# A change to a kernel

A Trainium2 kernel in raw Bass. Each change is traced through the code before it is run; then its result is given, and at the end why.

## The inputs

From the reference program:

~~~python
D_MODEL = 1024
BATCH = 1
SEQ = 512
DEPTH = 2
N_A_LAYERS = DEPTH // 2
N_B_LAYERS = DEPTH - N_A_LAYERS
D_FF = 2816
RMS_EPS = 1e-6
RWKV_HEAD_DIM = 64
RWKV_HEADS = D_MODEL // RWKV_HEAD_DIM
D_DECAY_LORA = 64
D_AAA_LORA = 64
D_MV_LORA = 32
D_GATE_LORA = 64
GN_EPS = 64e-5
DIL_GROUPS = ((128, 1), (512, 4), (2048, 16))
N_GROUPS = len(DIL_GROUPS)
ATTN_HEAD_DIM = 64
ATTN_HEADS = D_MODEL // ATTN_HEAD_DIM
Q_WIDTH = N_GROUPS * ATTN_HEADS * ATTN_HEAD_DIM
NEG_INF = -1e30
kernel_name = "rwkv7_yoco_dilated_macaron"
_drawn_inputs = setup_inputs
def setup_inputs(seed: int = 0) -> dict:
    key = jax.random.key(seed)
    ks = iter(jax.random.split(key, 40))
    f32 = jnp.float32
    D, F, NA, NB = D_MODEL, D_FF, N_A_LAYERS, N_B_LAYERS
    H, N = RWKV_HEADS, RWKV_HEAD_DIM
    def nrm(shape, scale):
        return jax.random.normal(next(ks), shape, f32) * scale
    def gain(shape):
        return 1.0 + nrm(shape, 0.02)
    def unif(shape, lo, hi):
        return jax.random.uniform(next(ks), shape, f32, lo, hi)
    return {
        "x": nrm((BATCH, SEQ, D), 1.0),
        "ffn_norm": gain((DEPTH, 2, D)),
        "ffn_w_in": nrm((DEPTH, 2, D, 2 * F), D ** -0.5),
        "ffn_w_out": nrm((DEPTH, 2, F, D), F ** -0.5),
        "mix_norm": gain((DEPTH, D)),
        "rwkv_mu": unif((NA, 6, D), 0.0, 1.0),
        "rwkv_w_rkv": nrm((NA, 3, D, D), D ** -0.5),
        "rwkv_w0": unif((NA, D), -5.0, -1.0),
        "rwkv_w1": nrm((NA, D, D_DECAY_LORA), D ** -0.5),
        "rwkv_w2": nrm((NA, D_DECAY_LORA, D), 0.1 * D_DECAY_LORA ** -0.5),
        "rwkv_a0": nrm((NA, D), 0.1),
        "rwkv_a1": nrm((NA, D, D_AAA_LORA), D ** -0.5),
        "rwkv_a2": nrm((NA, D_AAA_LORA, D), 0.5 * D_AAA_LORA ** -0.5),
        "rwkv_v0": 1.0 + nrm((NA - 1, D), 0.1),
        "rwkv_v1": nrm((NA - 1, D, D_MV_LORA), D ** -0.5),
        "rwkv_v2": nrm((NA - 1, D_MV_LORA, D), 0.5 * D_MV_LORA ** -0.5),
        "rwkv_g1": nrm((NA, D, D_GATE_LORA), D ** -0.5),
        "rwkv_g2": nrm((NA, D_GATE_LORA, D), D_GATE_LORA ** -0.5),
        "rwkv_k_k": 0.85 + nrm((NA, D), 0.05),
        "rwkv_k_a": 1.0 + nrm((NA, D), 0.05),
        "rwkv_r_k": nrm((NA, H, N), 0.1),
        "rwkv_ln_w": gain((NA, D)),
        "rwkv_ln_b": nrm((NA, D), 0.02),
        "rwkv_w_o": nrm((NA, D, D), D ** -0.5),
        "kv_norm": gain((D,)),
        "w_kv": nrm((D, 2 * Q_WIDTH), D ** -0.5),
        "k_norm": gain((N_GROUPS, ATTN_HEAD_DIM)),
        "attn_w_q": nrm((NB, D, Q_WIDTH), D ** -0.5),
        "q_norm": gain((NB, N_GROUPS, ATTN_HEAD_DIM)),
        "attn_w_o": nrm((NB, ATTN_HEADS * ATTN_HEAD_DIM, D), (ATTN_HEADS * ATTN_HEAD_DIM) ** -0.5),
    }
def setup_inputs(seed=0):
    import zlib
    import numpy as np
    out = dict(_drawn_inputs(seed))
    spreads = {}
    factors = {'ffn_norm': 3.323,
     'mix_norm': 2.884,
     'rwkv_w1': 8.0,
     'rwkv_w2': 8.0,
     'rwkv_k_k': 3.06,
     'rwkv_ln_w': 5.329,
     'rwkv_ln_b': 5.223,
     'kv_norm': 8.0,
     'k_norm': 8.0,
     'q_norm': 8.0}
    for name, (base, spread) in spreads.items():
        noise = np.random.default_rng([zlib.crc32(name.encode()), seed]).standard_normal(out[name].shape)
        drawn = base * np.exp(spread * noise) if base else spread * noise
        out[name] = __import__('jax').numpy.asarray(drawn.astype(out[name].dtype))
    for name, factor in factors.items():
        out[name] = (out[name] * factor).astype(out[name].dtype)
    return out
~~~

## The kernel

This version passes the check below. Parts that the changes do not touch are left out, as marked.

~~~python
from contextlib import ExitStack
import numpy as np
import concourse.bass as bass
from concourse import mybir
F32 = mybir.dt.float32
F32R = mybir.dt.float32r
ALU = mybir.AluOpType
ACT = mybir.ActivationFunctionType
AX = mybir.AxisListType
BF16 = mybir.dt.bfloat16
NEG = -1e30
P = 128
SLOTS = 4
LEAD = SLOTS - 1
# ... lines 15 to 33 left out
def rwkv_steps(pairs, chunks):
    order = []
    for entry in ORDER.split():
        place, n = entry.split(".")
        at = max(place.find("+"), place.find("-"))
# ... lines 39 to 56 left out
def build(nc, a, out, lo=0, upto=99):
    x_in = a["x"]
    _, T, D = x_in.shape
    KT = D // P
    FF = a["ffn_w_out"].shape[2]
    FT = FF // P
# ... lines 63 to 69 left out
    with ctx:
# ... lines 71 to 84 left out
        x, w_hi, ident, ones, par, stat, umask, lmask, ident2, head_ind = tensors(
# ... lines 86 to 88 left out
        (w_raw,) = tensors(ctx, w_raw=((SLOTS, CHUNK), F32))
# ... lines 90 to 93 left out
        (w_lo,) = tensors(ctx, w_lo=((SLOTS, CHUNK), F32R))
# ... lines 95 to 99 left out
        with ExitStack() as c:
# ... lines 101 to 111 left out
            wt_lo, wt_hi, gate, up, part = tensors(
                c, wt_lo=((SLOTS, 3, 2, P), F32R), wt_hi=((SLOTS, 3, 2, P), F32R), gate=((2, T), F32), up=((2, T), F32),
# ... lines 114 to 116 left out
        with ExitStack() as c:
            with ExitStack() as c1:
                lora_wa, lora_g, _, h, mixed, mix_hi, mix_lo, k_sq = tensors(
                    c1, lora_wa=((2, KT, P), F32), lora_g=((KT, P), F32), c1_gap=((32,), F32), h=((KT, T + 1), F32), mixed=((4, T), F32),
# ... lines 121 to 223 left out
        w_lo_ready = sem("w_lo_ready")
# ... lines 225 to 243 left out
        wt_step, wt_ready, wt_lo_ready, sums_step, normed_hi_ready, normed_lo_ready, product_done, snapshot = [sem(n) for n in (
            "wt_step", "wt_ready", "wt_lo_ready", "sums_step", "normed_hi_ready", "normed_lo_ready", "product_done", "snapshot")]
# ... lines 246 to 261 left out
             "attn_const", "negmax_ready", "scores_done", "p_ready", "pv_done", "converted", "merged",
             "exps_ready", "w_spread", "weighted", "o_hi_ready", "o_lo_ready", "spread_source", "picked_done")]
        u_copied = [sem(f"u_copied{f}") for f in range(2)]
        turn_done = [sem(f"turn_done{i}") for i in range(2)]
        turn_read = [sem(f"turn_read{i}") for i in range(2)]
        def plus(const, i, step):
            return const if i is None else i * step + const
        def load_chunk(sp, c, halves, i=None, step=0):
            s = c % SLOTS
            if i is not None or c >= SLOTS:
                sp.wait_ge(w_lo_ready, plus(c - SLOTS + 1, i, step))
            for h, (src, place) in enumerate(halves):
                sp.dma_start(place(w_raw[:, s, :]), src).then_inc(w_landed[s][h], 16)
        def row_halves(src):
            return [(src[:, h * 512:(h + 1) * 512], lambda slot, h=h: slot[:, h * 512:(h + 1) * 512])
                    for h in range(2)]
        def column_halves(srcs):
            return [(src, lambda slot, h=h: slot.rearrange("p (kt n) -> p kt n", kt=2)[:, :, h * 256:(h + 1) * 256])
                    for h, src in enumerate(srcs)]
        def split_hi(act, c, i=None, step=0):
            s = c % SLOTS
            for h in range(2):
                act.wait_ge(w_landed[s][h], plus((c // SLOTS + 1) * 16, i, step * 16 // SLOTS))
            if i is not None or c >= SLOTS:
                act.wait_ge(w_used, plus(c - SLOTS + 1, i, step))
            act.activation(w_hi[:, s, :], w_raw[:, s, :], ACT.Copy).then_inc(w_hi_ready, 1)
        def split_lo(pool, c, i=None, step=0):
            s = c % SLOTS
            pool.wait_ge(w_hi_ready, plus(c + 1, i, step))
            pool.tensor_tensor(w_lo[:, s, :], w_raw[:, s, :], w_hi[:, s, :].bitcast(F32),
                               ALU.subtract).then_inc(w_lo_ready, 1)
        def split_hi_run(act, c, n):
            if n >= 2 * SLOTS:
                with act.Fori(0, n // SLOTS) as i:
# ... lines 296 to 300 left out
        def split_lo_run(pool, c, n):
            if n >= 2 * SLOTS:
                with pool.Fori(0, n // SLOTS) as i:
                    for u in range(SLOTS):
                        split_lo(pool, c + u, i, SLOTS)
                c, n = c + n // SLOTS * SLOTS, n % SLOTS
            for u in range(n):
                split_lo(pool, c + u)
        def products(pe, o, s, w0, x_hi, x_lo, start, stop):
            hi, lo = w_hi[:, s, w0:w0 + P], w_lo[:, s, w0:w0 + P]
# ... lines 311 to 313 left out
        def products_turned(pe, o, s, w0, x_hi, x_lo, start, stop):
            hi, lo = w_hi[:, s, w0:w0 + 512], w_lo[:, s, w0:w0 + 512]
# ... lines 316 to 320 left out
        def update_dve(dve, ph):
# ... lines 322 to 338 left out
            def low(i):
                m = ph["order"][i]
                dve.wait_ge(xg_hi_ready, KT * p + i + 1)
                dve.scalar_tensor_tensor(xg_lo[:, m], x[:, m], col(ph["gain"], m), xg_hi[:, m].bitcast(F32),
                                         ALU.mult, ALU.subtract).then_inc(xg_lo_ready, 1)
# ... lines 344 to 371 left out
        def update_act(act, ph, first=0, end=KT):
            u, p, st = ph["x"], ph["prep"], ph["stat"]
            for i in range(first, end):
# ... lines 375 to 384 left out
                if u == 0 and i % 2 == 1 and i < 2 * LEAD - 2:
# ... lines 386 to 388 left out
        def mean_square_pe(pe, ph, b):
# ... lines 390 to 392 left out
            ts = slice(b * P, (b + 1) * P) if b < TB else slice(b - TB, T, TB)
# ... lines 394 to 437 left out
        PLAIN = 2
        TILES = FT - 2 * PLAIN
        WT_CHUNKS = 2 * TILES
        AHEAD = 6
        NORMED_STEPS = KT + 4
        C11, C21, C12, P5 = range(4)
        P1_DONE, P5_DONE, P6_DONE, P2_DONE, P7_DONE = range(1, 6)
        first, second = slice(0, HT), slice(HT, T)
        def seven_bank(n, m):
            return bank[4 * (n % 2) + m][:, 0:HT]
        def hid_at(f):
            return f - AHEAD if f >= AHEAD else f + FT - AHEAD
        def seven_start(ph):
            return ph["c0"] + PLAIN * G_CHUNKS
        def out_start(ph):
            return seven_start(ph) + WT_CHUNKS
        def ffn_load(sp, ph):
            n, c0 = ph["n"], ph["c0"]
            w_in = a["ffn_w_in"][n // 2, n % 2].rearrange("(kt p) (h n) -> p kt h n", p=P, h=2)
            w_out = a["ffn_w_out"][n // 2, n % 2]
            def group(g, js=range(G_CHUNKS)):
                for j in js:
                    load_chunk(sp, c0 + g * G_CHUNKS + j, column_halves([
                        w_in[:, 2 * j:2 * j + 2, h, g * 256:(g + 1) * 256] for h in range(2)]))
# ... lines 462 to 465 left out
            if ph["update"] is None:
                for gi in range(len(KV_GROUPS) - 2, len(KV_GROUPS)):
                    store_group(sp, plan[KV_PHASE - lo], gi)
            for g in range(1, PLAIN):
                group(g)
            cs, c1 = seven_start(ph), out_start(ph)
            with sp.Fori(0, TILES // 2) as i:
                for u in range(2):
                    for j in range(2):
                        load_chunk(sp, cs + 2 * u + j, [
                            (w_in[:, 4 * j:4 * j + 4, h, bass.ds((i * 2 + (u + 2 * PLAIN)) * P, P)],
                             lambda slot, h=h: slot.rearrange("p (kt g n) -> p kt g n", kt=4, g=2)[:, :, h, :])
                            for h in range(2)], i, SLOTS)
            for k in range(SLOTS):
                load_chunk(sp, c1 + k, row_halves(w_out[(k + AHEAD) * P:(k + AHEAD + 1) * P, :]))
            with sp.Fori(0, 3) as i:
                for u in range(SLOTS):
                    load_chunk(sp, c1 + SLOTS + u, row_halves(
                        w_out[bass.ds(i * (SLOTS * P) + (SLOTS + AHEAD + u) * P, P), :]), i, SLOTS)
            for k in range(4 * SLOTS, FT):
                f = (k + AHEAD) % FT
                load_chunk(sp, c1 + k, row_halves(w_out[f * P:(f + 1) * P, :]))
        def weight_blocks(s):
            raw = w_raw[:, s, :].rearrange("p (a b g n) -> p a b g n", a=2, b=2, g=2)
            return raw[:, :, 0, 0, :], raw[:, :, 0, 1, :], raw[:, :, 1, 0, :], raw[:, :, 1, 1, :]
        def weight_sums(dve, ph, q, i=None):
            c, at = seven_start(ph) + q, ph["nth"] * WT_CHUNKS + q
            s = c % SLOTS
            for h in range(2):
                dve.wait_ge(w_landed[s][h], plus((c // SLOTS + 1) * 16, i, 16))
            dve.wait_ge(w_used, plus(c - SLOTS + 1, i, SLOTS))
            b11, b12, b21, b22 = weight_blocks(s)
            t1, t2, t4 = (wt[:, s, n] for n in range(3))
            dve.tensor_tensor(t1, b12, b11, ALU.subtract).then_inc(wt_step, 1)
            dve.wait_ge(wt_step, plus(2 * at + 1, i, 2 * SLOTS))
            dve.tensor_tensor(t2, b22, t1, ALU.subtract).then_inc(wt_step, 1)
            dve.tensor_tensor(b12, b22, b12, ALU.subtract)
            dve.wait_ge(wt_step, plus(2 * at + 2, i, 2 * SLOTS))
            dve.tensor_tensor(t4, b21, t2, ALU.subtract).then_inc(wt_ready, 1)
        def weight_sums_lo(dve, ph, q, i=None):
            c = seven_start(ph) + q
# ... lines 507 to 512 stand in the diff
            act.wait_ge(wt_ready, plus(at + 1, i, SLOTS))
            act.wait_ge(w_used, plus(c - SLOTS + 1, i, SLOTS))
            act.activation(wt_hi[:, s], wt[:, s], ACT.Copy)
            act.activation(w_hi[:, s, :], w_raw[:, s, :], ACT.Copy).then_inc(w_hi_ready, 1)
        def normed_dve(dve, ph):
# ... lines 518 to 522 left out
            at = NORMED_STEPS * ph["nth"] + KT
            dve.wait_ge(sums_step, at)
            dve.tensor_tensor(s1, a21, a22, ALU.add).then_inc(sums_step, 1)
            dve.tensor_tensor(a21, a11, a21, ALU.subtract).then_inc(sums_step, 1)
            dve.wait_ge(sums_step, at + 1)
            dve.tensor_tensor(s2, s1, a11, ALU.subtract).then_inc(sums_step, 1)
            dve.wait_ge(sums_step, at + 3)
            dve.tensor_tensor(s4, a12, s2, ALU.subtract).then_inc(sums_step, 1)
        def normed_halves(t):
            return [t[:, 2 * h:2 * h + 2, e] for e in (1, 0) for h in range(2)]
        def normed_his(act, ph, part_of):
            places = list(zip(normed_halves(xa_hi), normed_halves(xa))) + [(xs_hi[:, n], xs[:, n]) for n in range(3)]
            act.wait_ge(sums_step, NORMED_STEPS * ph["nth"] + NORMED_STEPS)
            for dst, src in places[part_of]:
                act.activation(dst, src, ACT.Copy).then_inc(normed_hi_ready, 1)
        def normed_lo_dve(dve, ph):
            for n, (dst, src, hi) in enumerate(zip(normed_halves(xa_lo), normed_halves(xa), normed_halves(xa_hi))):
                dve.wait_ge(normed_hi_ready, 7 * ph["nth"] + n + 1)
                dve.tensor_tensor(dst, src, hi.bitcast(F32), ALU.subtract).then_inc(normed_lo_ready, 1)
        def normed_lo_pool(pool, ph):
            pool.wait_ge(sums_step, NORMED_STEPS * ph["nth"] + NORMED_STEPS)
            for n in range(3):
                pool.wait_ge(normed_hi_ready, 7 * ph["nth"] + 5 + n)
                pool.tensor_tensor(xs_lo[:, n], xs[:, n], xs_hi[:, n].bitcast(F32), ALU.subtract).then_inc(normed_lo_ready, 1)
        def hid_slot(k):
            return (hid_first[:, 0, k], hid_first[:, 1, k]) if k < 2 else (hid_hl[:, 0, (k - 2) % SLOTS], hid_hl[:, 1, (k - 2) % SLOTS])
        def hid_source(k, i=None):
            return hid[:, k] if i is None else hid[:, bass.ds(plus(k, i, SLOTS), 1), :].rearrange("p a t -> p (a t)")
        def hid_high(act, ph, k, i=None):
            base, c1 = ph["nth"] * FT, out_start(ph)
            act.wait_ge(hid_done, base + min(k + AHEAD + 1, FT) if k < AHEAD else base + FT)
            if k >= 2:
                act.wait_ge(w_used, plus(c1 + max(k - SLOTS + 1, 0) if k >= AHEAD else c1, i, SLOTS))
            act.activation(hid_slot(k)[0], hid_source(k, i), ACT.Copy).then_inc(hid_hi_ready, 1)
        def hid_low(dve, ph, k, i=None):
            base = ph["nth"] * FT
            hi, low = hid_slot(k)
            dve.wait_ge(hid_hi_ready, plus(base + k + 1, i, SLOTS))
            dve.tensor_tensor(low, hid_source(k, i), hi.bitcast(F32), ALU.subtract).then_inc(hid_lo_ready, 1)
        def ffn_act(act, ph):
            c0, base = ph["c0"], ph["nth"] * FT
            cs, c1 = seven_start(ph), out_start(ph)
            def silu(t):
                act.wait_ge(gate_scaled, 2 * PLAIN * ph["nth"] + t + 1)
                act.activation(gate[:, t % 2], gate[:, t % 2], ACT.Silu).then_inc(silu_done, 1)
            def his(q, i=None):
                if q < WT_CHUNKS:
                    weight_his(act, ph, q, i)
                else:
                    split_hi(act, c1 + q - WT_CHUNKS)
            def copy(n, product, dst, src, i=None):
                act.wait_ge(product_done, plus(5 * (ph["nth"] * TILES + n) + product, i, 10))
                act.activation(dst, src, ACT.Copy).then_inc(snapshot, 1)
            def second_silu(n, i=None):
                act.wait_ge(w_used, plus(cs + 2 * n + 2, i, SLOTS))
                act.activation(gate[:, n % 2, second], seven_bank(n, C21), ACT.Silu).then_inc(silu_done, 1)
            def frame(n, i=None):
                his(2 * n + 2, i)
                copy(n, P1_DONE, seven_bank(n, C21), seven_bank(n, C11), i)
                if n == 0:
                    for t in range(2 * PLAIN - 2, 2 * PLAIN):
# ... lines 584 to 590 left out
                if n == 0:
                    act.wait_ge(hid_done, base + 2 * PLAIN - 1)
# ... lines 593 to 598 left out
            normed_his(act, ph, slice(0, 4))
# ... lines 600 to 602 left out
            normed_his(act, ph, slice(4, 7))
# ... lines 604 to 610 left out
            for n in range(TILES - 2, TILES):
# ... lines 612 to 614 left out
            split_hi(act, c1 + 2)
            second_silu(TILES - 1)
            split_hi(act, c1 + 3)
            hid_high(act, ph, 2)
            hid_high(act, ph, 3)
            for j in range(SLOTS, AHEAD):
                split_hi(act, c1 + j)
                hid_high(act, ph, j)
            with act.Fori(0, 3) as i:
                for u in range(SLOTS):
                    split_hi(act, c1 + AHEAD + u, i, SLOTS)
                    hid_high(act, ph, AHEAD + u, i)
            for j in range(AHEAD + 3 * SLOTS, FT + LEAD):
                if c1 + j < CHUNKS:
                    split_hi(act, c1 + j)
                if j < FT:
                    hid_high(act, ph, j)
        def ffn_dve(dve, ph):
            c0, base = ph["c0"], ph["nth"] * FT
            cs = seven_start(ph)
            def times(t, f, dst, i=None):
                dve.wait_ge(silu_done, plus(base + t + 1, i, 2))
                dve.wait_ge(up_scaled, plus(base + t + 1, i, 2))
# ... lines 638 to 647 left out
            def ups(n, i=None):
                f = n % 2
                dve.wait_ge(snapshot, plus(4 * (ph["nth"] * TILES + n + 1), i, 8))
                dve.wait_ge(w_used, plus(cs + 2 * n + 2, i, SLOTS))
                dve.tensor_tensor(up[:, f, first], seven_bank(n, C12), part[:, f, 0], ALU.add)
                dve.tensor_tensor(up[:, f, second], seven_bank(n, P5), part[:, f, 1], ALU.add).then_inc(up_scaled, 1)
            def seven_times(n, i=None):
                t = 2 * PLAIN + n
                if i is None:
                    times(t, n % 2, hid[:, hid_at(t)])
                else:
                    times(t, n % 2, hid[:, bass.ds(plus(t - AHEAD, i, 2), 1), :].rearrange("p a t -> p (a t)"), i)
            def frame(n, i=None):
                if n < TILES - 1:
                    weight_sums(dve, ph, 2 * n + 3, i)
                if n == 0:
                    plain_scaled(PLAIN - 1)
                elif n > 0:
                    ups(n - 1, i)
                if n < TILES - 1:
                    weight_sums_lo(dve, ph, 2 * n + 2, i)
                if n == 0:
                    plain_times(PLAIN - 1)
                elif n > 0:
                    seven_times(n - 1, i)
                if n < TILES - 1:
                    weight_sums_lo(dve, ph, 2 * n + 3, i)
                if n < TILES - 2:
# ... lines 676 to 687 left out
            with dve.Fori(0, TILES // 2 - 3) as i:
                for u in range(2):
                    frame(4 + u, i)
            for n in range(TILES - 2, TILES):
# ... lines 692 to 694 left out
            ups(TILES - 1)
            seven_times(TILES - 1)
            for k in range(2, AHEAD):
                hid_low(dve, ph, k)
            with dve.Fori(0, 3) as i:
                for u in range(SLOTS):
                    hid_low(dve, ph, AHEAD + u, i)
            for k in range(AHEAD + 3 * SLOTS, FT):
                hid_low(dve, ph, k)
        def ffn_pool(pool, ph):
# ... lines 705 to 712 stand in the diff
            if ph["update"] is None:
                pe.wait_ge(v_even, 2 * (KEYS_GROUPS - 1))
                pe.wait_ge(v_odd, 2 * (KEYS_GROUPS - 1))
            def group(c, g, half, first=False):
                for j in range(G_CHUNKS):
                    s = (c + j) % SLOTS
                    pe.wait_ge(w_lo_ready, c + j + 1)
                    if j == 0 and g > 0 and base + g > 1:
                        pe.wait_ge(up_scaled, base + 2 * (g - 1))
                    for kk in range(2):
                        k = 2 * j + kk
                        if first:
                            pe.wait_ge(xg_lo_ready, KT * ph["prep"] + place(ph, k) + 1)
# ... lines 726 to 735 left out
            def product(n, q, o, weight, tokens, js=(0, 1), start=False):
                for j in js:
                    c = cs + 2 * n + j
# ... lines 739 to 746 left out
            def own(at):
                return lambda s, e: (w_hi[:, s, e * 512 + at * P:e * 512 + (at + 1) * P],
                                     w_lo[:, s, e * 512 + at * P:e * 512 + (at + 1) * P])
            def summed(w):
                return lambda s, e: (wt_hi[:, s, w, e], wt_lo[:, s, w, e])
# ... lines 752 to 755 left out
            b11, t3, b21, b22 = (own(at) for at in range(4))
            t1, t2, t4 = (summed(w) for w in range(3))
            a11, a12, s3, a22 = normed(0, first), normed(1, first), normed(0, second), normed(1, second)
            s1, s2, s4 = (token_sums(w) for w in range(3))
            def seven(n, i=None):
                def read(count):
                    pe.wait_ge(snapshot, plus(4 * (ph["nth"] * TILES + n) + count, i, 8))
                q = 2 * n
                c11, c21, c12, p5 = (seven_bank(n, m) for m in (C11, C21, C12, P5))
                pe.wait_ge(w_lo_ready, plus(cs + q + 2, i, SLOTS))
                if n == 0:
                    pe.wait_ge(normed_lo_ready, 7 * (ph["nth"] + 1))
                pe.wait_ge(hid_done, base + 2 if n == 0 else plus(base + n + 3, i, 2))
                product(n, q, c11, b11, a11, start=True).then_inc(product_done, 1)
                pe.wait_ge(wt_lo_ready, plus(ph["nth"] * WT_CHUNKS + q + 2, i, SLOTS))
                product(n, q, p5, t1, s1, start=True).then_inc(product_done, 1)
                read(1)
                product(n, q, c21, t2, s2).then_inc(product_done, 1)
                product(n, q, c11, b21, a12).then_inc(product_done, 1)
                read(2)
                product(n, q, c21, t3, s3).then_inc(product_done, 1)
                product(n, q, c12, b22, s4, js=(0,))
# ... lines 778 to 786 left out
            for n in range(2):
                seven(n)
            with pe.Fori(0, TILES // 2 - 1) as i:
                for u in range(2):
                    seven(2 + u, i)
            def rows(k, start=False, stop=False, i=None):
                c = c1 + k
                pe.wait_ge(w_lo_ready, plus(c + 1, i, SLOTS))
                pe.wait_ge(hid_lo_ready, plus(base + k + 1, i, SLOTS))
                hi, low = hid_slot(k)
                for m in range(KT):
                    if start and m % 4 == 0:
                        pe.wait_ge(hid_done, base + FT - (0 if m >= 4 else 1))
                    last = products(pe, bank[m][:, :], c % SLOTS, m * P, hi, low, start, stop)
                    if stop and m < KT - 1:
# ... lines 802 to 805 left out
            with pe.Fori(0, 3) as i:
                for u in range(SLOTS):
                    rows(AHEAD + u, i=i)
            for k in range(AHEAD + 3 * SLOTS, FT):
                rows(k, stop=k == FT - 1)
# ... lines 811 to 891 left out
        def mix_lo_dve(dve, n):
            s = n % RING
            dve.wait_ge(mix_hi_ready, n + 1)
            dve.tensor_tensor(mix_lo[:, s], mixed[:, s], mix_hi[:, s].bitcast(F32),
                              ALU.subtract).then_inc(mix_lo_ready, 1)
# ... lines 897 to 899 left out
        def scale_lora_dve(dve):
# ... lines 901 to 910 left out
            for (_, own), (_, shifted) in zip(lora_places(1), lora_places(0)):
                dve.tensor_tensor(own, own, shifted, ALU.subtract).then_inc(rwkv_const, 1)
        def before_rwkv_dve(dve, ph):
# ... lines 914 to 924 left out
            dve.wait_ge(w_used, ph["c0"] - FT)
# ... lines 926 to 929 left out
        def rwkv_load(sp, ph):
# ... lines 931 to 933 left out
            sp.wait_ge(w_used, c0 - FT)
# ... lines 935 to 1001 left out
        def value_halves(m, odd):
# ... lines 1003 to 1005 left out
            for hh in range(2):
                dst = slice((1 - hh) * CH, (2 - hh) * CH)
# ... lines 1008 to 1049 left out
        def rwkv_project_dve(dve, ph):
# ... lines 1051 to 1070 left out
            for n in range(RING, MIX_TILES):
                mix_dve(dve, n)
                mix_lo_dve(dve, n)
                if n == 2 * KT + LEAD:
# ... lines 1075 to 1085 left out
        def rwkv_project_pe(pe, ph):
# ... lines 1087 to 1096 left out
                        mean_square_pe(pe, ph, b)
                if k == 4:
                    spread_pe(pe, ph)
            def row(i, k, ms):
                t = i * KT + k
                s, slot = (c0 + t) % SLOTS, t % RING
                pe.wait_ge(w_lo_ready, c0 + t + 1)
                pe.wait_ge(mix_lo_ready, t + 1)
                for m in ms:
                    if k == 0 and i == 0:
                        if m < 3:
                            pe.wait_ge(lora_scaled, (1, 3, 2)[m])
                    elif k == 0:
                        pe.wait_ge(projection_copied, 8 * (i - 1) + m + 1)
                    if i < 2:
                        last = products(pe, bank[m][:, :], s, m * P, mix_hi[:, slot], mix_lo[:, slot], k == 0, k == KT - 1)
                    else:
                        last = products_turned(pe, bank[m][:, :], s, m % 2 * 512,
                                               mix_hi[:, slot, m // 2 * P:m // 2 * P + P],
                                               mix_lo[:, slot, m // 2 * P:m // 2 * P + P], k == 0, k == KT - 1)
# ... lines 1117 to 1170 left out
        def work_free(pe, q, w):
            b, before = work_place[q, w]
            if before > 0:
                after_read(pe, *work_order[taken[b][before - 1]])
        def work_full(eng, q, *names):
            if q >= 0:
                eng.wait_ge(work_done, max(work_at[q, w] for w in names) + 1)
        def read_work(ins, q, w):
            ins.then_inc(work_read[read_at[q, w][0]], 1)
        def after_read(eng, q, w):
            if q >= 0:
                engine, n = read_at[q, w]
                eng.wait_ge(work_read[engine], n)
        def need(eng, name, q, n=None):
            per = EVENTS[name]
            if q >= 0 and per * q + (per if n is None else n) > 0:
                eng.wait_ge(S[name], per * q + (per if n is None else n))
        def done(ins, name):
            ins.then_inc(S[name], 1)
        def head(hh):
            return slice(hh * CH, (hh + 1) * CH)
# ... lines 1192 to 1206 left out
        def values_copied(eng, m):
            eng.wait_ge(v_even_copied, 2 * (m + 1))
            eng.wait_ge(v_odd_copied, 2 * (m + 1))
# ... lines 1210 to 1644 left out
        def ylo_pool(pool, q, _):
            need(pool, "y_hi", q)
            done(pool.tensor_tensor(y_lo[:, q], ys[:, :], y_hi[:, q].bitcast(F32), ALU.subtract), "y_lo")
        def ylast_dve(dve, q, _):
            need(dve, "y_hi", q)
            done(dve.tensor_tensor(y_lo[:, q], ys[:, :], y_hi[:, q].bitcast(F32), ALU.subtract), "y_lo")
# ... lines 1651 to 1699 left out
        def rwkv_act(act, ph):
# ... lines 1701 to 1706 left out
            split_hi_run(act, ph["c0"] + 3 * KT + SLOTS, min(KT - 1, CHUNKS - ph["c0"] - 3 * KT - SLOTS))
# ... lines 1708 to 1714 left out
        def rwkv_pool(pool, ph):
            pool_masks(pool)
            split_lo_run(pool, ph["c0"] + LEAD, KT)
            pool.memset(inorms_padded, 0.0).then_inc(sel_ready, 1)
            split_lo_run(pool, ph["c0"] + KT + LEAD, KT)
            pool_select(pool, ph)
            split_lo(pool, ph["c0"] + 2 * KT + LEAD)
            pool.wait_ge(projection_copied, 8 + 1)
            for step in (kp_pool, bkb_pool, bkk_pool, rk_pool):
                step(pool, 0, 0)
            split_lo_run(pool, ph["c0"] + 2 * KT + RING, KT - RING)
            for kind, q, n in steps:
                if kind == "wolo":
                    need(pool, "y", q - 1)
                    need(pool, "join", q)
                    split_lo(pool, ph["c0"] + 3 * KT + n)
# ... lines 1731 to 1733 left out
            split_lo_run(pool, ph["c0"] + 3 * KT + 2, min(KT + LEAD - 2, CHUNKS - ph["c0"] - 3 * KT - 2))
        def rwkv_pe(pe, ph):
            rwkv_project_pe(pe, ph)
            values_copied(pe, 2)
            c0 = ph["c0"] + 3 * KT
            assert c0 % SLOTS == 2
            early, late = (3, 4, 2, 6, 7, 5), SCAN_BANKS
            def wo_rows(k, ms):
                pe.wait_ge(w_lo_ready, c0 + k + 1)
                need(pe, "y_lo", k)
                for m in ms:
                    if k == 0 and m == 5:
                        need(pe, "yt", PAIRS_H - 1)
                    if k == 0 and m == 2:
                        after_read(pe, *work_order[taken[2][-1]])
# ... lines 1749 to 1766 left out
        COLS = 512
# ... lines 1768 to 1780 left out
        def qkv_source(kind, g, hf, j):
            w, first = (a["attn_w_q"][0], 0) if kind == "q" else (a["w_kv"], 0 if kind == "k" else NG * D)
            first += g * D + hf * COLS
            return [(w[(2 * j + kk) * P:(2 * j + kk + 1) * P, first:first + COLS],
                     lambda slot, kk=kk: slot[:, kk * COLS:(kk + 1) * COLS]) for kk in range(2)]
        def qkv_load(sp, ph):
            n_v = 0
            for gi, grp in enumerate(ph["groups"]):
                for j in range(QKV_CHUNKS):
                    load_chunk(sp, ph["c0"] + gi * QKV_CHUNKS + j, qkv_source(*grp, j))
# ... lines 1791 to 1820 left out
        def regroup_dve(dve, ph, gi):
            if gi != first_regrouped(ph) - 1:
                return
            for k in range(KT):
                dve.wait_ge(xg_hi_ready, KT * ph["prep2"] + k + 1)
                dve.scalar_tensor_tensor(regrouped(xg_lo[:, k]), strided(x[:, k]), col(ph["gain"], k),
                                         regrouped(xg_hi[:, k].bitcast(F32)), ALU.mult, ALU.subtract).then_inc(xg_lo_ready, 1)
# ... lines 1828 to 1841 left out
                    last = pe.transpose(bank[4 * (gi % 2) + b][:, r * P:(r + 1) * P], raw[:, b, r * P:(r + 1) * P],
                                        ident[:, :])
                last.then_inc(group_turned, 1)
        def qkv_pe(pe, ph):
            for gi, grp in enumerate(ph["groups"]):
                for j in range(QKV_CHUNKS):
                    c = ph["c0"] + gi * QKV_CHUNKS + j
                    pe.wait_ge(w_lo_ready, c + 1)
                    for kk in range(2):
                        k = 2 * j + kk
                        if gi == 0:
                            pe.wait_ge(xg_lo_ready, KT * ph["prep"] + k + 1)
                        if gi == first_regrouped(ph):
                            pe.wait_ge(xg_lo_ready, KT * ph["prep2"] + k + 1)
                        for b in range(TB):
# ... lines 1857 to 1864 left out
                            ts = slice(b * P, (b + 1) * P)
# ... lines 1866 to 1881 left out
        def qkv_act(act, ph):
            act.wait_ge(root_ready, ph["cols"] + 1)
            for gi, (kind, g, hf) in enumerate(ph["groups"]):
# ... lines 1885 to 1888 left out
                for j in range(QKV_CHUNKS - last_group):
                    if end - QKV_CHUNKS + SLOTS + j < CHUNKS:
# ... lines 1891 to 1918 left out
        def stores_before(ph, gi):
            return sum(1 for i in range(gi) if i % 2 == gi % 2)
# ... lines 1921 to 1981 left out
        def qkv_pool(pool, ph):
            c = ph["c0"] + LEAD
            n = min(len(ph["groups"]) * QKV_CHUNKS, CHUNKS - c)
            if ph["groups"] is KV_GROUPS:
                split_lo_run(pool, c, n)
                return
            steps = attn_mask_steps(pool)
            pool.wait_ge(x_new, KT * (ph["x"] + 1))
            for t in range(max(n, len(steps))):
                if t < n:
                    split_lo(pool, c + t)
                if t < len(steps):
                    if t < n:
                        pool.wait_ge(w_lo_ready, c + t + 1)
                    steps[t]().then_inc(attn_mask_step, 1)
                    pool.wait_ge(attn_mask_step, t + 1)
        UNITS_A = [(q, f, half) for q in range(PAIRS_H) for f in range(2) for half in range(2)]
        NU = len(UNITS_A)
        WO_ORDER = (4, 5, 6, 7, 0, 1, 2, 3)
        def attn_mask_steps(pool):
            causal, band = masks_f[:, 0], masks_f[:, 1]
# ... lines 2003 to 2053 left out
        def load_wo(sp, ph, j):
            k, first = j % SLOTS * 2, 0 if j >= SLOTS else COLS
            load_chunk(sp, ph["c0"] + len(Q_GROUPS) * QKV_CHUNKS + j, [
                (a["attn_w_o"][0, (k + kk) * P:(k + kk + 1) * P, first:first + COLS],
                 lambda slot, kk=kk: slot[:, kk * COLS:(kk + 1) * COLS]) for kk in range(2)])
        def score_bank(i, hh):
            return bank[2 * (i % 2) + hh]
        def scores_pe(pe, i):
# ... lines 2062 to 2068 left out
            for b in (2 * half, 2 * half + 1):
                blk = slice(b * P, (b + 1) * P)
# ... lines 2071 to 2074 left out
                for g, (k0, k1) in parts:
                    at = (b % 2) * 256 + (P if g == 2 or f == 0 and b == 0 else 0)
                    for hh in range(2):
                        rows = slice(hh * HD, (hh + 1) * HD)
                        last = pe.matmul(score_bank(i, hh)[:, at:at + (k1 - k0) * P], q_all[rows, q, g, blk],
# ... lines 2080 to 2092 left out
        def pv_pe(pe, i):
# ... lines 2094 to 2102 left out
            for e in range(2):
                b = 2 * half + e
                for kb in range(2):
                    if f == 0 and b == 0 and kb == 0:
                        continue
                    for hh in range(2):
                        cols = slice(hh * HD, (hh + 1) * HD)
# ... lines 2110 to 2124 left out
        BATCHES = ((0, HEADS - 2, 0, 7), (HEADS - 2, HEADS, 2 * HEADS - 4, 3))
# ... lines 2126 to 2131 left out
        def pick_dve(dve, n):
            h0, h1, at, to = BATCHES[n]
            cols = 2 * (h1 - h0)
            dve.wait_ge(converted, n + 1)
            for b in range(TB):
                dve.tensor_tensor(picked[:, b, at:at + cols], bank[to][:, b * P:b * P + TB * cols].rearrange(
                    "p (r c) -> p c r", r=TB), onehot[:, :].unsqueeze(1).to_broadcast([P, cols, TB]), ALU.mult
                    ).then_inc(picked_done, 1)
        def differences_dve(dve, n):
            h0, h1, at, _ = BATCHES[n]
            cols = 2 * (h1 - h0)
            neg0, neg1 = sums[:, 0, :, 0, h0:h1], turned[:, :, at:at + h1 - h0]
            dve.wait_ge(picked_done, TB * (n + 1))
            dve.tensor_reduce(turned[:, :, at:at + cols], picked[:, :, at:at + cols, :], AX.X, ALU.add).then_inc(merged, 1)
# ... lines 2146 to 2148 left out
            dve.tensor_tensor(joint[:, 1, :, h0:h1], joint[:, 0, :, h0:h1], neg0, ALU.subtract).then_inc(merged, 1)
            dve.tensor_tensor(joint[:, 2, :, h0:h1], joint[:, 0, :, h0:h1], neg1, ALU.subtract).then_inc(merged, 1)
# ... lines 2151 to 2154 left out
        def weights_dve(dve, n):
            h0, h1, at, _ = BATCHES[n]
            sum0, sum1 = sums[:, 0, :, 1, h0:h1], turned[:, :, at + h1 - h0:at + 2 * (h1 - h0)]
# ... lines 2158 to 2169 left out
        def attn_pe(pe, ph):
# ... lines 2171 to 2173 left out
            for i in range(2, NU + 2):
# ... lines 2175 to 2184 left out
                    convert_pe(pe, 0)
                if i == NU:
                    pe.wait_ge(p_ready, 4 * NU)
                    convert_pe(pe, 1)
            c0 = ph["c0"] + len(Q_GROUPS) * QKV_CHUNKS
            def wo_row(j, kk, k, m0):
                pe.wait_ge(w_lo_ready, c0 + j + 1)
                for m in range(m0, m0 + 4):
                    last = products(pe, bank[m][:, :], (c0 + j) % SLOTS, kk * COLS + m % 4 * P,
                                    o_hl[:, k, 0], o_hl[:, k, 1], k == 0, k == KT - 1)
                    if k == KT - 1 and m % 4 != 3:
                        last.then_inc(out_done, 1)
                if kk == 1:
# ... lines 2198 to 2224 left out
        def attn_act(act, ph):
            qkv_act(act, ph)
            for i in range(1, NU + 1):
                if i < NU:
                    exps_act(act, i)
                if i == SLOTS:
                    split_hi(act, ph["c0"] + len(Q_GROUPS) * QKV_CHUNKS + LEAD)
# ... lines 2232 to 2237 left out
            c = ph["c0"] + len(Q_GROUPS) * QKV_CHUNKS + LEAD
# ... lines 2239 to 2250 left out
            for q in range(PAIRS_H):
# ... lines 2252 to 2257 left out
                if q in (5, 7) and c + q // 2 - 1 < CHUNKS:
                    split_hi(act, c + q // 2 - 1)
            if c + 3 < CHUNKS:
                split_hi(act, c + 3)
            update_act(act, ph["next"], 0, 4)
            split_hi_run(act, c + 4, min(KT - 4, CHUNKS - c - 4))
# ... lines 2264 to 2270 left out
        def attn_dve(dve, ph):
# ... lines 2272 to 2298 left out
            def low(q):
                dve.wait_ge(o_hi_ready, q + 1)
                dve.tensor_tensor(o_hl[:, q, 1], q_all[:, q, 0], o_hl[:, q, 0].bitcast(F32),
                                  ALU.subtract).then_inc(o_lo_ready, 1)
# ... lines 2303 to 2358 left out
        plan = [ffn(0, 1.0), mix0, ffn(1, 1.0), kv, ffn2, attn, ffn(3, 1.0)][lo:upto]
        plan += [dict(gain=None, scale=0.5 if "n" in plan[-1] else 1.0, stats=0, chunks=0)]
        c, u, p, st, ssqs, cols, rstds, outs, ffns, before = 0, 0, 0, 0, 0, 0, 0, 0, 0, None
        for ph in plan:
# ... lines 2363 to 2390 left out
            before = ph
            ph["nth"] = ffns
            ffns += "n" in ph
        CHUNKS = c
# ... lines 2395 to 2455 left out
~~~

## The check

Each version is built for the chip and then run in the instruction-level simulator with its race detector on. The run must end, and the outputs must be finite and agree with the reference within bounds. A version can fail by a data race, a semaphore race, a deadlock, NaN or inf, wrong values, a read of memory that it has not written, or a refusal by the build. The simulator fills memory that was never written with NaN and refuses most reads of bytes that still belong to an earlier tile.

## Change 1, to the kernel above

~~~diff
--- before.py
+++ after.py
@@ -507,6 +507,7 @@
             s = c % SLOTS
             dve.wait_ge(w_hi_ready, plus(c + 1, i, SLOTS))
             dve.tensor_tensor(wt_lo[:, s], wt[:, s], wt_hi[:, s].bitcast(F32), ALU.subtract).then_inc(wt_lo_ready, 1)
+            split_lo(dve, c, i, SLOTS)
         def weight_his(act, ph, q, i=None):
             c, at = seven_start(ph) + q, ph["nth"] * WT_CHUNKS + q
             s = c % SLOTS
@@ -705,8 +706,9 @@
             for c in range(ph["c0"] + LEAD, seven_start(ph)):
                 split_lo(pool, c)
             normed_lo_pool(pool, ph)
-            cs = seven_start(ph)
-            split_lo_run(pool, cs, min(WT_CHUNKS + FT + LEAD, CHUNKS - cs))
+            c1 = out_start(ph)
+            pool.wait_ge(w_lo_ready, c1)
+            split_lo_run(pool, c1, min(FT + LEAD, CHUNKS - c1))
         def ffn_pe(pe, ph):
             c0, base = ph["c0"], ph["nth"] * FT
             cs, c1 = seven_start(ph), out_start(ph)
~~~

### Trace

1. Hunk 1 adds `split_lo(dve, c, i, SLOTS)` at the end of `weight_sums_lo`. DVE now waits on `w_hi_ready`, reads `w_raw[:, s]` and `w_hi[:, s]`, writes `w_lo[:, s]` and increments `w_lo_ready`. Hunk 2 makes Pool skip chunks `cs` to `c1-1`, wait `w_lo_ready >= c1`, then run `split_lo_run` from `c1` for `min(FT + LEAD, CHUNKS - c1)` chunks.

2. Numbers: FT = 2816/128 = 22, TILES = 22 - 4 = 18, WT_CHUNKS = 36. Eight K-tiles at two per chunk give G_CHUNKS = 4. For the first FFN with `c0` = 0, `cs` = 8 and `c1` = 44. Pool ends at 44 + 22 + 3 = 69 chunks, the same end as before (8 + 36 + 22 + 3).

3. Is every chunk 8..43 split once? Frame n calls `weight_sums_lo` with 2n+2 and 2n+3 while n < 17. Frame 0 covers q = 2, 3 and frame 16 covers 34, 35. The Fori has 18/2 - 3 = 6 trips over n = 4 + u. In trip 0, u = 0, q = 10: c = 18, wait 19; in trip 3, wait 31; in trip 5, u = 1, q = 13: c = 21, wait 22 + 20 = 42. These match four chunks per trip, and the slot is unchanged by a step of 4. The calls for q = 0 and 1 must precede frame 0, in left-out lines. The count closes.

4. Is the operand legal, and are the bytes settled? DVE already writes `wt_lo`, an F32R buffer, from SBUF inputs by the same kind of subtract, so `w_lo` is allowed. `weight_sums` rewrites `b12` in `w_raw`; ACT waits `wt_ready` before making `w_hi`, and the new instruction waits `w_hi_ready >= c+1`. ACT waited `w_used >= c-3`, so the old reader of the `w_lo` slot has finished.

5. Can a cycle arise? The new DVE wait repeats the wait standing just above it, so DVE gains no new dependency. Pool's wait for 44 is met after DVE's increment for chunk 43; nothing DVE needs on that path comes from Pool's chunk 44. The handover back to Pool is closed by `pool.wait_ge(w_lo_ready, c1)`.

6. What closes the handover from Pool to DVE? Pool issues `split_lo` for chunks 3..7, the last bringing `w_lo_ready` to 8. DVE's first increment is for chunk 8. Its wait is `w_hi_ready >= 9`, an ACT event. ACT for chunk 8 waits `wt_ready` and `w_used >= 5`; PE reaching 5 proves only that chunk 4 was split. The Trainium skill's overview says that engines run in parallel and synchronize only through semaphores, so Pool being earlier in the program is no order.

7. Could another DVE wait cover Pool's last chunks? `weight_sums(q=1)` waits for chunk 9 to land, whose load waited `w_lo_ready >= 6`. `weight_sums(q=2)`, if ahead of the q = 0 low part, waits chunk 10's landing, whose load waited for 7, and `w_used >= 7`, meaning chunk 6 was used. Neither proves chunk 7 is split. The load of chunk 11 waits for 8, but the DVE wait on it is `weight_sums(2 * n + 3)` in frame 0, after q = 0 and 1. `plain_scaled(PLAIN - 1)`, which also needs the last plain group, stands in frame 0 too. The prologue lines are left out; the printed frame places q = 0 and 1 before both.

8. What follows? With chunks up to 6 split, the count is 7. Pool's chunk 7 and DVE's chunk 8 can then increment in either order. PE's `pe.wait_ge(w_lo_ready, c + j + 1)` for chunk 7 is a wait for 8, and so is SP's load of chunk 11 (11 - 4 + 1 = 8). DVE's increment can satisfy both while Pool has not written `w_lo[:, 3]`. PE would then read a stale low part, and SP would overwrite `w_raw[:, 3]` beneath Pool's read. Formerly one Pool queue made all these increments, so the count named the chunk.

9. Does the same handover recur? Each later FFN has the same shape, with `split_lo(pool, c)` up to `seven_start` and DVE from there. Pool's `normed_lo_pool` afterwards is needed by PE's `seven`, not by DVE before its split.

10. Forecast: slots, counts and the return handover hold. The entry handover leaves a wait for `cs` that either Pool's or DVE's increment can meet. The semaphore fault comes before the data overlap it permits, so a semaphore race is expected first; the remaining doubt is an unseen prologue wait on Pool.

Verdict before the run: it fails with a semaphore race (chance of passing: 22 in 100).

### Result

The version failed with a semaphore race.

~~~text
SemaphoreRace: DVE (I-5769) increments semaphore 179:w_lo_ready from 8 to 9 and is not ordered after SP (I-22485)'s wait for it >= 7, which can be met by Pool (I-1340) (incremented it to 7) and also by this update: on hardware the wait may pass after either.
~~~

## Trying a fix

Step 6 found it: semaphore 179, `w_lo_ready`, takes DVE's increment from 8 to 9 for chunk 8, unordered after Pool's increment to 7 or SP's wait for 7, which precedes chunk 10's load. A wait on DVE for all `cs` Pool increments is needed before its first split.

~~~diff
--- before.py
+++ after.py
@@ -508,4 +508,6 @@
             dve.wait_ge(w_hi_ready, plus(c + 1, i, SLOTS))
             dve.tensor_tensor(wt_lo[:, s], wt[:, s], wt_hi[:, s].bitcast(F32), ALU.subtract).then_inc(wt_lo_ready, 1)
+            if q == 0:
+                dve.wait_ge(w_lo_ready, c)
             split_lo(dve, c, i, SLOTS)
         def weight_his(act, ph, q, i=None):
~~~

The wait puts every DVE increment after Pool's last plain chunk in each FFN, so waits up to `cs` count only ordered increments; Pool's wait for `c1` still closes the return. ACT makes chunk 7 before chunk 8, whose `w_hi` DVE already awaits, so a cycle is unlikely. The remaining risk is the left-out prologue, which likely calls q = 0 first, and a hidden second fault. Chance of passing: 86 in 100.

The patched version passed the check.

The run confirms that the entry handover was the fault: DVE's first split of each FFN now waits until the count is `cs`, so the patch cures it without undoing the move. It gives up DVE's low part of chunk `cs` overlapping Pool's last plain splits. That q = 0 comes first was a guess at left-out lines; the pass fits it. The patched version was not run on a chip.

## Why change 1 failed

A wait for at least a count is safe against an increment ordered after the wait, or after the increments that the wait counted; DVE's first increment was ordered after neither. It matters here because the semaphore is one total for two producers, and no wait ahead of DVE's first split covered Pool's last increments. Before the change, Pool's program order alone protected these waits.

A chip would be exposed too: engines synchronize only through semaphores, per the Trainium skill, so the chunk 10 load could overwrite `w_raw` slot 2 before Pool reads chunk 6 (not run).

The trace in hindsight. The forecast was right. Steps 6 and 8 decided it and hold. Step 8 followed the wait for 8 (chunk 7, load of chunk 11); the message names an earlier wait of the same handover, for the load of chunk 10.

Step 7 left open whether `weight_sums(q=2)` precedes the first low part. The message settles that it does not: that call needs chunk 10 landed, which would have ordered DVE after SP's wait. Steps 3 and 7 rested on left-out prologue lines. The stale low part and the `w_raw[:, 3]` overwrite of step 8 were not observed in a run; in the patched version DVE adds to the count only after Pool's split of chunk `cs - 1`, so neither can arise from this handover.

To carry over. When part of a run of increments on one counting semaphore moves to another engine, check at the handover that the new engine's first increment is ordered after every wait for the old engine's last counts, or after the increments that those waits count; a wait only at the return handover does not cover it.
